# A change to a kernel

A Trainium2 kernel in Tile. Each change is traced through the code before it is run; then its result is given, and at the end why.

## The inputs

From the reference program:

~~~python
D_MODEL = 1024
BATCH = 1
SEQ = 1024
DEPTH = 2
CTX_LEN = 256
GRID_W = 64
N_MIXERS = 3
MIXER_POOL = 0
MIXER_ATTN = 1
MIXER_RET = 2
POOL_WINDOWS = (2, 4, 8, 16)
POOL_GROUP = D_MODEL // 4
ATTN_HEADS = 8
ATTN_KV_HEADS = 2
ATTN_HEAD_DIM = D_MODEL // ATTN_HEADS
ATTN_GROUP = ATTN_HEADS // ATTN_KV_HEADS
Q_BLOCK = 128
ROPE_THETA = 10000.0
RET_HEADS = 4
RET_DK = D_MODEL // RET_HEADS
RET_DV = 2 * D_MODEL // RET_HEADS
RET_CHUNK = 128
D_FF = 2816
CONV_WIDTH = 3
EPS = 1e-6
kernel_name = 'hybrid_pool_gqa_retention_convffn_dit'
_drawn_inputs = setup_inputs
def setup_inputs(seed: int = 0) -> dict:
    key = jax.random.key(seed)
    ks = jax.random.split(key, 22)
    n_pool, n_attn, n_ret = _layer_counts()
    d = D_MODEL
    def nrm(k, shape):
        return jax.random.normal(k, shape, jnp.float32)
    def w(k, shape, fan_in, gain=1.0):
        return nrm(k, shape) * (gain * fan_in ** -0.5)
    def ones_noise(k, shape):
        return 1.0 + 0.05 * nrm(k, shape)
    decay_base = jnp.asarray(np.log(2.0 ** (5 + np.arange(RET_HEADS)) - 1.0).astype(np.float32))
    return {
        'x': nrm(ks[0], (BATCH, SEQ, d)),
        'c': nrm(ks[1], (BATCH, d)),
        'ctx': nrm(ks[2], (BATCH, CTX_LEN, d)),
        'c_ctx': nrm(ks[3], (d,)),
        'ada_w': w(ks[4], (DEPTH, d, 6 * d), d, 0.5),
        'ada_b': 0.01 * nrm(ks[5], (DEPTH, 6 * d)),
        'norm_w': ones_noise(ks[6], (DEPTH, 2, d)),
        'pool_w': w(ks[7], (n_pool, 4, POOL_GROUP, POOL_GROUP), POOL_GROUP),
        'pool_b': 0.01 * nrm(ks[8], (n_pool, d)),
        'pool_scale': ones_noise(ks[9], (n_pool, d)),
        'attn_w_qkv': w(ks[10], (n_attn, d, (ATTN_HEADS + 2 * ATTN_KV_HEADS) * ATTN_HEAD_DIM), d),
        'attn_q_gain': ones_noise(ks[11], (n_attn, ATTN_HEAD_DIM)),
        'attn_k_gain': ones_noise(ks[12], (n_attn, ATTN_HEAD_DIM)),
        'attn_w_o': w(ks[13], (n_attn, ATTN_HEADS * ATTN_HEAD_DIM, d), ATTN_HEADS * ATTN_HEAD_DIM),
        'ret_w_in': w(ks[14], (n_ret, d, 2 * RET_HEADS * RET_DK + 2 * RET_HEADS * RET_DV), d),
        'ret_decay_logit': decay_base[None, None, :] + 0.1 * nrm(ks[15], (n_ret, 2, RET_HEADS)),
        'ret_gn_w': ones_noise(ks[16], (n_ret, RET_HEADS * RET_DV)),
        'ret_w_out': w(ks[17], (n_ret, RET_HEADS * RET_DV, d), RET_HEADS * RET_DV),
        'ffn_w_up': w(ks[18], (DEPTH, d, 2 * D_FF), d),
        'ffn_conv_w': w(ks[19], (DEPTH, CONV_WIDTH, 2 * D_FF), CONV_WIDTH),
        'ffn_conv_b': 0.01 * nrm(ks[20], (DEPTH, 2 * D_FF)),
        'ffn_w_down': w(ks[21], (DEPTH, D_FF, d), D_FF),
    }
def setup_inputs(seed=0):
    import zlib
    import numpy as np
    out = dict(_drawn_inputs(seed))
    spreads = {}
    factors = {'ctx': 8.0,
     'c_ctx': 3.441,
     'ada_b': 3.839,
     'pool_b': 8.0,
     'pool_scale': 3.914,
     'attn_q_gain': 8.0,
     'attn_k_gain': 8.0,
     'ffn_conv_b': 8.0}
    for name, (base, spread) in spreads.items():
        noise = np.random.default_rng([zlib.crc32(name.encode()), seed]).standard_normal(out[name].shape)
        drawn = base * np.exp(spread * noise) if base else spread * noise
        out[name] = __import__('jax').numpy.asarray(drawn.astype(out[name].dtype))
    for name, factor in factors.items():
        out[name] = (out[name] * factor).astype(out[name].dtype)
    return out
~~~

## The kernel

This version passes the check below. Parts that the changes do not touch are left out, as marked.

~~~python
from contextlib import ExitStack
import numpy as np
import concourse.bass as bass
import concourse.tile as tile
from concourse import mybir
from concourse.masks import make_identity
from concourse._compat import with_exitstack
F32 = mybir.dt.float32
F32R = mybir.dt.float32r
AF = mybir.ActivationFunctionType
ALU = mybir.AluOpType
AX = mybir.AxisListType
PSUM = bass.MemoryType.PSUM
DRAM = bass.MemoryType.DRAM
P = 128
# ... lines 16 to 28 left out
GRID_W = 64
# ... lines 30 to 39 left out
def _rope_table():
# ... lines 41 to 43 left out
    row = (pos // GRID_W).astype(np.float32)[:, None] * inv
    col = (pos % GRID_W).astype(np.float32)[:, None] * inv
    t = np.concatenate([np.cos(row), np.cos(col), np.sin(row), np.sin(col)], axis=1)
    return np.ascontiguousarray(t.astype(np.float32))
def _band_table():
# ... lines 49 to 51 left out
    for g, w in enumerate(WINDOWS):
# ... lines 53 to 64 left out
def backbone(ctx: ExitStack, tc: tile.TileContext, io, out: bass.AP):
# ... lines 66 to 76 left out
    cp = ctx.enter_context(tc.tile_pool(name="const", bufs=1))
# ... lines 78 to 84 left out
    mod = cp.tile([P, 2, 6, 2, KT], F32, name="mod")
# ... lines 86 to 93 left out
    def at(kb, *shape, r=False):
        n, o = int(np.prod(shape)), int(round(kb * 1024))
        key = o, n, r
        if key not in placed:
            placed[key] = nc.alloc_sbuf_tensor_at(
                f"a{o}_{n}{'r' if r else ''}", [P, n], F32R if r else F32, offset=arena0 + o).ap()
        v = placed[key]
        if len(shape) == 2:
            v = v.rearrange("p (a b) -> p a b", b=shape[1])
        elif len(shape) == 3:
            v = v.rearrange("p (a b c) -> p a b c", b=shape[1], c=shape[2])
        return v
# ... lines 106 to 144 left out
    def on(t, *fns):
        for fn in fns:
            todo.append((t, len(todo), fn))
# ... lines 148 to 188 left out
    def queue(key, kb, fn):
        loads.append((tenant.get(kb), fn))
# ... lines 191 to 195 left out
    def queue_ada(n, kb):
        def fn():
# ... lines 198 to 200 left out
        queue(n, kb, fn)
# ... lines 202 to 224 left out
    def to_row(src, n, r, ps, stg):
        nc.tensor.transpose(ps[0 : n * KT, 0:P], src, ident)
        nc.vector.tensor_copy(stg[0 : n * KT], ps[0 : n * KT, 0:P])
        nc.sync.dma_start(row_d[r : r + n].rearrange("s (k p) -> (s k) p", p=P), stg[0 : n * KT])
# ... lines 229 to 237 left out
    def turned_rows(row, pt):
        for b in range(2):
            nc.tensor.transpose(pt[:, b * P : (b + 1) * P], row[:, b * P : (b + 1) * P], ident)
        return pt[:, 0:256].rearrange("p (b j r) -> p b j r", b=2, j=4)
    def ada_row(row=None):
        row = arow0() if row is None else row
        nc.vector.tensor_copy(row, bank(7)[:, 0:256])
        arows.append(row)
    arows = []
    def ada_turn(u, pt):
        ptv = turned_rows(arows.pop(), pt)
        bias = adab[0][:, u * 8 : u * 8 + 8].rearrange("p (j b) -> p b j", b=2)
        for s in range(2):
            nc.vector.tensor_tensor(
                out=mod[:, 0, u, s].rearrange("p (j b) -> p b j", b=2), in0=ptv[:, :, :, s], in1=bias, op=ALU.add)
    def scale_cols(l, sub, streams):
        for s in range(streams):
            m = mod[:, l, 3 * sub + 1, s]
# ... lines 256 to 266 left out
    def make_bands():
        o = 0
        for v in (1, 2):
            eng = nc.vector if v == 1 else nc.gpsimd
            eng.tensor_copy(bands[v], bands[0])
            for g, w in enumerate(WINDOWS):
# ... lines 273 to 281 left out
    def window(kt, o, n):
# ... lines 283 to 288 left out
        for i in tiles:
            first = i * P - w // 2 + 1
            a, b = max(first, o), min(i * P + P + w // 2, o + n)
            if a < b:
                parts.append((i, a, b, BOFF[g] - first))
        ps = one()
        for q, (i, a, b, sh) in enumerate(parts):
# ... lines 296 to 299 left out
    def fold_scale(s, kt):
        g, b = divmod(kt, 2)
        hi, lo, a = pwl[s][0][:, g, b], pwl[s][1][:, g, b], mod[:, 0, 1, s, kt : kt + 1]
# ... lines 303 to 306 left out
    def mix_cols():
        for s in range(2):
            nc.vector.tensor_tensor(out=mixa[:, s], in0=mod[:, 0, 2, s], in1=poolscale, op=ALU.mult)
# ... lines 310 to 331 left out
    def shift_a():
        nc.gpsimd.memset(zs, 0.0)
        for s in range(2):
            sh = mod[:, 0, 0, s]
            for g, w in enumerate(WINDOWS):
# ... lines 337 to 366 left out
    tenant.update({kb: "windows" for kb in (112, 116)})
# ... lines 368 to 391 left out
    for q, u in enumerate(units0[:5]):
# ... lines 393 to 409 left out
    for n, i in enumerate((0, 1, 8, 9, 2, 3, 4, 5, 6, 7)):
# ... lines 411 to 414 left out
    for n, i in enumerate((8, 9, 0, 1, 2, 3, 4, 5, 6, 7)):
# ... lines 416 to 432 left out
    def play(pe, acts):
        acts = sorted(acts, key=lambda a: a[0])
        t = n = 0
        for dur, fn in pe:
# ... lines 437 to 439 left out
            fn()
            t += dur
        for _, fn in acts[n:]:
            fn()
# ... lines 444 to 460 left out
    place = {(j, op): slots[4 * j + n] for j in range(2) for n, op in enumerate(PLAIN)}
    place.update({(j, op): slots[(8 * (j - 1) + n) % 12] for j in range(2, NJ) for n, op in enumerate(OPS)})
# ... lines 463 to 525 left out
    def timed(t, gaps, fns):
        return [(t + g, fn) for g, fn in zip(gaps, fns)]
# ... lines 528 to 556 left out
    def queue_up(j):
        for p in range(2):
            def fn(p=p):
# ... lines 560 to 562 left out
            queue((j, p), raw_kb[2 * (j % 2) + p], fn)
# ... lines 564 to 576 left out
    for _, _, fn in sorted(todo, key=lambda e: e[:2]):
        fn()
    def turn_h2(o, kt, pt):
# ... lines 580 to 584 left out
        sc, sh = mod[:, 0, 4, s, kt : kt + 1], mod[:, 0, 3, s, kt : kt + 1]
# ... lines 586 to 611 left out
    ada5_rows = [(0.2, lambda: ada_turn(5, bank(7)[:, 256:512])), (0.1, lambda: to_row(mod[:, 0, 5], 2, 0, bank(7), at(145, P)))]
    pe, end, use = turns[:3], {}, {}
    rest = turns[3:]
    def put(items, j=None, p=None, every=0, also=()):
        also = list(also)
        t0 = span(pe)
        for n, item in enumerate(items):
            pe.append(item)
            if every and rest and n % every == every - 1:
                pe.append(rest.pop(0))
            if also:
                pe.append(also.pop(0))
# ... lines 624 to 656 left out
    acts += [(t_lat + 2 + n, lambda m=m: t0_hi(m)) for n, m in enumerate((1, 0, 2, 3))]
    acts += [(t_lat + 6 + n, lambda m=m: t0_lo(m)) for n, m in enumerate((1, 0, 2, 3))]
    for j, t in ((0, end0), (1, end1)):
        acts += ctx_acts(j, end[j, "Gb"], end[j, "Vb"]) + lat_acts(j, t - 0.7 + 1.3 * j, t - 0.7, t + 4 + 1.2 * j)
    acts += [(t_raw + 0.1 * n, lambda op=op: w0_make(1, op)) for n, op in enumerate(PLAIN)]
    t_made = 0
    for j in range(2, NJ):
        if j < last:
            acts.append((max(t_made, use[j, "a11"][0] - 9) + 0.01, lambda j=j: w0_load(j + 1)))
        for n, op in enumerate(OPS):
# ... lines 667 to 669 left out
            acts.append((t, lambda j=j, op=op: w0_make(j, op)))
# ... lines 671 to 676 left out
    wd0 = Ring((at(a, D, r=True), at(b, D, r=True)) for a, b in ((80, 84), (88, 92), (124, 112), (116, 132)))
    g0_raw = Ring(at(o, 512) for o in (108, 110, 144, 146))
    g0_sp = Ring(hl(o, 512) for o in (120, 137, 64, 68))
    x0_in = Ring(at(o, D) for o in (76, 128))
    g2rows = [at(72, D), at(56, D)]
    dw_raw, dg_raw, d0 = {}, {}, {}
    def d0_wload(n):
        if n < len(seq0):
            dw_raw[n] = raw()
            nc.sync.dma_start(dw_raw[n], io["ffn_w_down"][0, seq0[n][1] * P : (seq0[n][1] + 1) * P])
    def d0_gload(n):
        if n < len(seq0):
            g, f = seq0[n]
            tiles = GROUPS0[g]
            dg_raw[n] = g0_raw()[:, 0 : len(tiles) * P]
            a = 0
            while a < len(tiles):
                m = 1
                while a + m < len(tiles) and tiles[a + m] == tiles[a] + m:
                    m += 1
                nc.sync.dma_start(dg_raw[n][:, a * P : (a + m) * P], g0_d[f][:, tiles[a] * P : (tiles[a] + m) * P])
                a += m
    def d0_split(n):
        if n < len(seq0):
            w, u = dw_raw.pop(n), dg_raw.pop(n)
            ws, gs = wd0(), tuple(x[:, 0 : u.shape[1]] for x in g0_sp())
            split(*gs, u, nc.vector)
            split(*ws, w)
            d0[n] = ws, gs
    def d0_next(n):
        d0_split(n)
        d0_wload(n + 4)
        d0_gload(n + 4)
    def d0_items(n, a):
        g, f = seq0[n]
        i = GROUPS0[g][a]
        def mm(half):
            (wh, wl), (gh, gl) = d0[n]
            c = half * 512
            mm3(bank(BANKS0[i][half]), gh[:, a * P : (a + 1) * P], gl[:, a * P : (a + 1) * P], wh[:, c : c + 512],
                wl[:, c : c + 512], f == 0, f == last)
        return [(T3, lambda half=half: mm(half)) for half in range(2)]
    xin0 = {}
    def x0_get(i):
        xin0[i] = x0_in()
        nc.sync.dma_start(xin0[i], x1_d[i * P : (i + 1) * P])
    def d0_out(i, half):
        c = half * 512
        v = tm(i, c, c + 512)
        nc.vector.tensor_tensor(out=v, in0=bank(BANKS0[i][half]), in1=g2rows[int(i >= NLT)][:, c : c + 512], op=ALU.mult)
        nc.vector.tensor_tensor(out=v, in0=v, in1=xin0[i][:, c : c + 512], op=ALU.add)
    rows = {2: 2, 5: 3}
    accs = [at(32 + 4 * s, D) for s in range(4)] + [at(92, D)]
    arow = [[at(o + 4 * q, D) for q in range(2)] for o in (48, 84)]
    ada_list = [(u, k) for u in range(6) for k in range(KT)]
    ADA0 = 3 * KT
    small = Ring((None,))
    def acc_of(u, s):
        return accs[2 * u + s if u < 2 else 0 if u == 2 else 4]
    def ada_row1(n):
        return arow[n >= ADA0][n % 2]
    def ada_load(n):
        u, k = ada_list[n]
        nc.sync.dma_start(ada_row1(n), ada_w[1, k * P : (k + 1) * P, u * D : (u + 1) * D])
    def ada_op(n):
        u, k = ada_list[n]
        streams = 2 if u < 2 else 1
        def op(s):
            acc, cc, wt = acc_of(u, s), c_t[:, k, s : s + 1], ada_row1(n)
            if n < ADA0 and k == 0:
                nc.vector.tensor_scalar(out=acc, in0=wt, scalar1=cc, scalar2=None, op0=ALU.mult)
            elif n < ADA0:
                nc.vector.scalar_tensor_tensor(out=acc, in0=wt, scalar=cc, in1=acc, op0=ALU.mult, op1=ALU.add)
            else:
                nc.gpsimd.tensor_scalar(out=wt if k else acc, in0=wt, scalar1=cc, scalar2=1.0, op0=ALU.mult, op1=ALU.mult)
            if n >= ADA0 and k:
                return
            if s == streams - 1 and n + 2 not in (ADA0, ADA0 + 1, len(ada_list), len(ada_list) + 1):
                ada_load(n + 2)
        return [lambda s=s: op(s) for s in range(streams)]
# ... lines 757 to 763 stand in the diff
            for s, acc in enumerate(av):
                for j in range(4):
                    nc.tensor.matmul(
                        ps[32 * j : 32 * j + 32], ones[:, s], acc[:, j * 256 : (j + 1) * 256],
                        start=s == 0, stop=s == streams - 1, tile_position=(0, 32 * j))
            nc.vector.tensor_copy(row, ps)
        def turn():
            ptv = turned_rows(row, small())
            for s in range(streams):
                nc.vector.tensor_tensor(out=mod[:, 1, u, s].rearrange("p (j b) -> p b j", b=2), in0=ptv[:, :, :, s],
                                        in1=bias, op=ALU.add)
            if u in (1, 4):
# ... lines 776 to 782 stand in the diff
    wq = {2: hl(0, KT, 512), 0: hl(32, KT, 512), 1: (at(80, KT, 512, r=True), at(64, KT, 512, r=True))}
    h1s = [hl(148, KT, P), hl(96, KT, P)]
    xh_, xf_ = at(104, D), at(108, D)
    kth, ktl = hl(112, KVH, TOK)
    NH = HEADS + KVH
    qks = [at(132 + 5 * q, NH, HD) for q in (2, 0)]
    qtmp, qtmp7 = at(137, NH, HD), at(40, NH, HD)
    vlat, vc = at(TM + 32, NLT, KVH * HD), at(156, NT - NLT, KVH * HD)
    css = [at(158 + 0.5 * q, 2, 64) for q in range(2)]
    wraws = {}
    wq_raw = Ring(at(o, D) for o in (96, 100, 148, 152))
    def wq_load(cg, q):
        wt = (wq_raw if cg == 2 else raw)().rearrange("p (k f) -> p k f", k=2)
        nc.sync.dma_start(wt, w_qkv[:, 2 * q : 2 * q + 2, cg * 512 : (cg + 1) * 512])
        wraws[cg, q] = wt
    def wq_split(cg, q, eng=None):
        hi, lo = (w[:, 2 * q : 2 * q + 2] for w in wq[cg])
        split(hi, lo, wraws.pop((cg, q)), eng)
    def stream(i):
        return int(i >= NLT)
    def norm_a(i, xh):
        nc.scalar.activation(xh, tm(i), AF.Square, accum_out=st[:, 0, i : i + 1])
        rstd_a(st[:, 0, i : i + 1], D, st[:, 2, i : i + 1])
    def norm_b(i, xh):
        rstd_b(st[:, 0, i : i + 1], D, *(st[:, q, i : i + 1] for q in range(1, 4)))
        nc.scalar.activation(xh, tm(i), AF.Copy, scale=st[:, 2, i : i + 1])
    def turn_half(i, l, sub, hf, xh, f, pt, on_act=False):
        s = stream(i)
        for q in range(4):
            nc.tensor.transpose(pt[:, q * P : (q + 1) * P], xh[:, (4 * hf + q) * P : (4 * hf + q + 1) * P], ident)
        for q in range(4):
            kt = 4 * hf + q
            o, sc, sh = (f[:, kt * P : (kt + 1) * P], mod[:, l, 3 * sub + 1, s, kt : kt + 1],
                         mod[:, l, 3 * sub, s, kt : kt + 1])
            if on_act:
                nc.scalar.activation(o, pt[:, q * P : (q + 1) * P], AF.Identity, scale=sc, bias=sh)
            else:
                nc.vector.tensor_scalar(out=o, in0=pt[:, q * P : (q + 1) * P], scalar1=sc, scalar2=sh,
                                        op0=ALU.mult, op1=ALU.add)
    def turn_tile(i, l, sub, xh, f, hi, lo, banks, on_act=False):
        for hf in range(2):
            turn_half(i, l, sub, hf, xh, f, banks(), on_act)
        split(hi, lo, f.rearrange("p (k t) -> p k t", k=KT))
    def prep_a(i):
        if i < NLT:
            nc.sync.dma_start(x2_d[i * P : (i + 1) * P], tm(i))
        norm_a(i, xh_)
    def rope_in(i):
        nc.sync.dma_start(css[i % 2].rearrange("p a b -> p (a b)"), io["rope"][i * P : (i + 1) * P])
    def prep_s(i):
        norm_b(i, xh_)
    def prep_b(i, hf, pt, on_act=False):
        turn_half(i, 1, 0, hf, xh_, xf_, pt, on_act)
        if hf:
            split(*h1s[i % 2], xf_.rearrange("p (k t) -> p k t", k=KT), None if i else nc.vector)
    def prep_items(i, banks, on_act=False):
        return [(0.45, lambda hf=hf: prep_b(i, hf, banks(), on_act)) for hf in range(2)]
    mmb = Ring(bank(b) for b in (4, 0, 1, 2, 3))
    def project(i, cg, bank_=None):
        hh, hlo = h1s[i % 2]
        wh, wl = wq[cg]
        qk = qks[i % 2]
        ps = []
        def mm(k):
            if not k:
                ps.append(mmb() if bank_ is None else bank_)
            mm3(ps[0], hh[:, k], hlo[:, k], wh[:, k], wl[:, k], k == 0, k == KT - 1)
        def evac():
            if cg < 2:
                nc.scalar.copy(qk[:, 4 * cg : 4 * cg + 4].rearrange("p h d -> p (h d)"), ps[0])
            else:
                nc.scalar.copy(qk[:, HEADS:NH].rearrange("p h d -> p (h d)"), ps[0][:, 0:256])
                nc.scalar.copy(vlat[:, i] if i < NLT else vc[:, i - NLT], ps[0][:, 256:512])
        return [(T3, lambda k=k: mm(k)) for k in range(KT)] + [(0, evac)]
    def shape_qk(i, which, part):
        lat = i < NLT
        h0, h1 = (0, HEADS) if which == "q" else (HEADS, NH)
        nh = h1 - h0
        qk = qks[i % 2]
        qv, tmp = qk[:, h0:h1], (qtmp7 if i == NLT - 1 and which == "q" else qtmp)[:, h0:h1]
# ... lines 863 to 911 left out
    def shape_acts(i, which, *times):
        return [(t, lambda p=p: shape_qk(i, which, p)) for p, t in enumerate(times[: 3 if i < NLT else 2])]
# ... lines 914 to 924 left out
    acts += [(base + 60 + n, lambda i=i: x0_get(i)) for n, i in enumerate(outs0[:2])]
    ada_ops = {u: [op for n, e in enumerate(ada_list) if e[0] == u for op in ada_op(n)] for u in range(6)}
# ... lines 927 to 933 left out
    for g, tiles in enumerate(GROUPS0):
# ... lines 935 to 937 left out
        for f in range(end_f):
            n = n0 + f
            acts.append((span(pe) + 2.7 * (n == 1), lambda n=n: d0_next(n + 2)))
            if g == 2 and f == end_f - 1:
                acts.append((span(pe) + 0.01, lambda n=n: d0_next(n + 3)))
# ... lines 943 to 947 left out
        if g == 2:
            tail = span(pe)
            acts.append((tail, lambda: d0_next(n0 + NJ - 1)))
# ... lines 951 to 953 left out
        else:
            for f in range(end_f, NJ):
                acts.append((span(pe) + 1.4 * (f - end_f), lambda n=n0 + f: d0_next(n + 2)))
        for a, i in enumerate(tiles):
# ... lines 958 to 963 left out
    small.n = 0
    acts += [(ta + 8 + 4.5 * n, op) for n, op in enumerate(op for u in range(3) for op in ada_ops[u])]
    acts += [(tb + 3, lambda: setattr(small, "items", [bank(4), bank(5)]))]
    acts += [(tc_ + 3, lambda: setattr(small, "items", [bank(2), bank(3)]))]
    for u, t in enumerate((tb + 12, tb + 60, tc_ + 10)):
        acts += [(t + 9 * n, fn) for n, fn in enumerate(ada_reduce(u))]
# ... lines 970 to 1017 left out
        for o, n in parts:
            mm3(psum[:, par * TOK + o : par * TOK + o + n], qh[:, h], ql[:, h],
                kth[:, kv, o : o + n], ktl[:, kv, o : o + n], True, True)
    def soft_max(u, h):
        par = h % 2
        pb, s_ = probs[(4 * u + h) % len(probs)], stt[:, 4 * (u % 2) + h]
        nc.vector.tensor_scalar(out=pb, in0=psum[:, par * TOK : (par + 1) * TOK], scalar1=-1.0, scalar2=None,
                                op0=ALU.mult, op1=ALU.min, accum_out=s_[:, 0:1])
    def soft_exp(u, h):
        pb, s_ = probs[(4 * u + h) % len(probs)], stt[:, 4 * (u % 2) + h]
        nc.scalar.activation(pb, pb, AF.Exp, scale=-1.0, bias=s_[:, 0:1], accum_out=s_[:, 1:2])
    def soft_div(u, h):
        pb, s_ = probs[(4 * u + h) % len(probs)], stt[:, 4 * (u % 2) + h]
        nc.vector.reciprocal(s_[:, 2:3], s_[:, 1:2])
        nc.gpsimd.tensor_scalar(out=pb, in0=pb, scalar1=s_[:, 2:3], scalar2=1.0, op0=ALU.mult, op1=ALU.mult)
    turned = {}
    def turn_p(n):
        u, k = divmod(n, NT)
        pt = ptb()
        for h in range(NHG):
            nc.tensor.transpose(pt[:, h * P : (h + 1) * P], probs[(4 * u + h) % len(probs)][:, k * P : (k + 1) * P], ident)
        turned[n] = pts()
        split(*turned[n], pt, nc.vector)
    def pv(n):
        u, k = divmod(n, NT)
        i, kv = divmod(u, KVH)
        ph, pl = turned.pop(n)
        mm3(bank(7), vh[:, k, kv * HD : (kv + 1) * HD], vl[:, k, kv * HD : (kv + 1) * HD], ph, pl, k == 0, k == NT - 1)
        if k == NT - 1:
            nc.scalar.copy(tm(i, kv * 512, (kv + 1) * 512), bank(7))
    wos = {}
    def wo_load(k):
        wos[k] = woraw()
        nc.sync.dma_start(wos[k], io["attn_w_o"][0, k * P : (k + 1) * P])
    def wo_split(k):
        split(woh[:, k], wol[:, k], wos.pop(k))
    def v_split(a, b, src):
        split(vh[:, a:b], vl[:, a:b], src, nc.vector)
    LOOK = 3
    TS, TT = 2.5 * T3, 0.44
    i7 = NLT - 1
    p70, p71 = project(i7, 0), project(i7, 1, bank(7))
    pe += project(i7, 2) + [(0.9, lambda: turn_q(i7 - 2, ptb))] + p70 + p71[:7] + [(0.2, lambda: turn_k(i7, ptb()))] + p71[7:]
    ahead = [(0, h) for h in range(NHG)] + [(1, 0), (1, 1)]
    for n, e in enumerate(ahead):
        t = span(pe) + TS
        pe += [(TS, lambda e=e: score(*e))]
        acts += [(t - 0.1, lambda e=e: soft_max(*e))]
        if n < 5:
            acts += [(t, lambda e=e: soft_exp(*e)), (t + 2.4, lambda e=e: soft_div(*e))]
    acts += shape_acts(i7, "k", base + 5.3, base + 6.5, base + 7)
    acts += [(base + 6, lambda: q_split(0)), (base + 11.5, lambda: q_split(1)), (base + 7.5, lambda: v_split(0, NLT, vlat)),
             (base + 14.1, lambda: v_split(NLT, NT, vc)), (base + 16.7, lambda: shape_qk(i7, "q", 0))]
    pe += [(TT, lambda n=n: turn_p(n)) for n in range(LOOK)]
    play(pe, acts)
    osp = [hl(96, KT, P), hl(140, KT, P)]
    grow, g2r, xr = at(104, D), at(128, D), at(148, D)
    def out_split(i):
        split(*osp[i % 2], tm(i).rearrange("p (h t) -> p h t", h=KT))
    def xr_load(i):
        nc.sync.dma_start(xr, x2_d[i * P : (i + 1) * P])
    def out_begin():
        row_in(grow, 2)
        out_split(0)
        xr_load(0)
        nc.scalar.activation(st[:, 3, 0:1], eps, AF.Sqrt)
    heads = {7: 1, 0: 2, 2: 3, 5: 0}
    NTOT = NU * NT
    small.items = ptb.items
    for q in range(2):
        ada_load(ADA0 + q)
    def ada_add(n):
        nc.gpsimd.tensor_tensor(out=accs[4], in0=accs[4], in1=ada_row1(n), op=ALU.add)
        if n + 2 < len(ada_list):
            ada_load(n + 2)
    extra = {}
    slots = [n for n in range(NT, NTOT) if n % NT in (4, 8)]
    for n, t in zip(range(ADA0, len(ada_list)), slots):
        u, k = ada_list[n]
        extra[t] = ada_ops[u][k]
# ... lines 1098 to 1104 stand in the diff
    side[NTOT - NT] = out_begin
    side.update(zip((4, 6, 7, 9, 11, 13), [lambda: shape_qk(i7, "q", 1)] + rope_ops(i7, "q")))
    for n in range(NTOT):
        u, k = divmod(n, NT)
        if n + LOOK < NTOT:
            turn_p(n + LOOK)
        new = []
        if k in heads:
            h = heads[k]
            us = u + (2 if h < 2 else 1)
            if us < NU:
                score(us, h)
                new.append((us, h))
        pv(n)
        for e in pend:
            soft_exp(*e)
        divs, pend = pend, []
        for e in new:
            soft_max(*e)
        for e in divs:
            soft_div(*e)
        pend = new
        if k == 0 and u + 2 < NU:
            q_split(u + 2)
        if n in side:
            side[n]()
        if n in extra:
            extra[n]()
        if u in wo_at and k == 1:
            wo_load(wo_at[u])
        if u in wo_at and k == 6:
            wo_split(wo_at[u])
    h3 = {0: (at(112, KT, 512, r=True), at(0, KT, 512, r=True)), 512: (at(16, KT, 512, r=True), at(152, KT, 512, r=True))}
    xh_ = at(132, D)
    mmb = Ring(bank(b) for b in (0, 1, 2, 3))
    tp = Ring(bank(b) for b in (4, 5, 6, 7))
    def out_half(i, half):
        oh, ol = osp[i % 2]
        ps = mmb()
        c = half * 512
        for k in range(KT):
            mm3(ps, oh[:, k], ol[:, k], woh[:, k, c : c + 512], wol[:, k, c : c + 512], k == 0, k == KT - 1)
        v = tm(i, c, c + 512)
        nc.vector.tensor_tensor(out=v, in0=ps, in1=grow[:, c : c + 512], op=ALU.mult)
        nc.vector.tensor_tensor(out=v, in0=v, in1=xr[:, c : c + 512], op=ALU.add)
    late_lo = []
    def turn3(i):
        f = tm(i)
        for hf in range(2):
            turn_half(i, 1, 1, hf, xh_, f, tp())
        hi, lo = (h[:, :, (i % 4) * P : (i % 4 + 1) * P] for h in h3[i // 4 * 512])
        if i == NLT - 2:
            late_lo.append(lambda: nc.vector.tensor_tensor(
                out=lo, in0=f.rearrange("p (k t) -> p k t", k=KT), in1=hi.bitcast(F32), op=ALU.subtract))
            nc.scalar.copy(hi, f.rearrange("p (k t) -> p k t", k=KT))
        else:
            split(hi, lo, f.rearrange("p (k t) -> p k t", k=KT), nc.vector if i == NLT - 1 else None)
    HK = KT // 2
    g_d = dram.tile([NJ, P, LAT], F32, name="g_d")
    w_up1 = io["ffn_w_up"][1].rearrange("(k p) f -> p k f", p=P)
    raws = Ring(at(o, D) for o in (168, 172, 208, 212))
    sf_early, sf_late = ([at(o, HK, P) for o in q] for q in ((172, 174, 144, 146), (128, 130, 108, 110)))
    gate_w = [hl(16, KT, P), hl(152, KT, P)]
    gate_early = [tuple(at(o, KT, P, r=True) for o in q) for q in ((108, 128), (136, 168))]
    value_early = hl(96, KT, P)
    sum_w = [[hl(o, HK, P) for o in (96, 100, 104, 136, 196)], [hl(o, HK, P) for o in (200, 148, 132, 180, 176)]]
    s1c = [at(140, 512), at(142, 512)]
    vsum, rsum = at(144, 512), at(146, 512)
    cs1 = (at(188, LAT), at(192, LAT))
    tfs = [at(40 + 16 * m, HK, 512) for m in range(4)]
    tsp = [(at(32 + 16 * m, HK, 512, r=True), at(40 + 16 * m, HK, 512, r=True)) for m in range(4)]
    feat = tm_lat.rearrange("p i (k t) -> p i k t", k=KT)
    xs = {1: tuple(h[:, :HK] for h in h3[0]), 2: tuple(h[:, HK:] for h in h3[0]), 3: tuple(h[:, HK:] for h in h3[512]),
          5: tsp[0], 6: tsp[1], 7: tsp[2], 4: tsp[3]}
    wraw = {}
    def w_load(j):
        for part in range(2):
            wraw[j, part] = raws().rearrange("p (k f) -> p k f", k=KT)
            c = part * DFF + j * P
            nc.sync.dma_start(wraw[j, part], w_up1[:, :, c : c + P])
# ... lines 1185 to 1278 left out
    for i in range(NLT):
# ... lines 1280 to 1294 left out
        if i == NLT - 2:
            split(*value_early, wraw[0, 1])
            for fn in w_sums(1)[:2]:
                fn()
    for fn in w_sums(1)[2:]:
        fn()
# ... lines 1301 to 1319 left out
    acts += [(14 + 0.1 * n, lambda m=m, q=q: t_hi(m, q)) for n, (m, q) in enumerate(((1, 0), (0, 0), (1, 1), (0, 1)))]
    acts += [(18.5, lambda: t_lo(1, nc.vector)), (18.6, lambda: t_lo(0, nc.vector))]
    acts += [(18.7, lambda: w_split(1, 3)), (18.8, lambda: w_split(1, 0)), (18.9, lambda: w_load(2)), (20, lambda: w_split(1, 4)), (20.1, lambda: w_split(2, 5))]
    acts += [(19 + 0.1 * n, lambda m=m, q=q: t_hi(m, q)) for n, (m, q) in enumerate(((2, 0), (2, 1), (3, 0), (3, 1)))]
# ... lines 1324 to 1326 left out
    for j in range(2, NJ):
        t = end[j - 2, 4]
        for q in range(4):
            acts.append((t + (5.05 + 0.6 * (q - 2) if j == 2 and q > 1 else 0.3 + 0.01 * q), lambda j=j, q=q: w_sums(j)[q]()))
        for q, which in enumerate((5, 1, 0, 2, 3, 4)):
            if j > 2 or q:
                acts.append((t + 4.4 + 0.6 * q, lambda j=j, which=which: w_split(j, which)))
        if j + 1 < NJ:
            acts.append((t + 0.1, lambda j=j: w_load(j + 1)))
# ... lines 1336 to 1383 left out
    for g, tiles in enumerate(GROUPS):
        m = len(tiles)
        tail = 2 if g < len(GROUPS) - 1 else 4
        for f in range(NJ - tail):
            n = g * NJ + f
            acts.append((t, lambda n=n: (dn_split(n + AHEAD), dn_load(n + AHEAD + 4))))
# ... lines 1390 to 1392 left out
            for q, a in todo_:
                for half in range(2):
                    pe.append((T3, lambda q=q, a=a, half=half: dn_mm(q, a, half)))
# ... lines 1396 to 1398 left out
        for n in range(g * NJ + NJ - tail, g * NJ + NJ):
            acts.append((t + 1.36 * (n % NJ - NJ + tail), lambda n=n: (dn_split(n + AHEAD), dn_load(n + AHEAD + 4))))
        for a, i in enumerate(tiles):
            for half in range(2):
                for n in range(g * NJ + NJ - tail, g * NJ + NJ):
                    pe.append((T3, lambda n=n, a=a, half=half: dn_mm(n, a, half)))
                t = span(pe)
                acts.append((t + 0.05, lambda i=i, half=half: dn_out(i, half)))
# ... lines 1407 to 1428 left out
~~~

## The check

Each version is built for the chip and then run in the instruction-level simulator with its race detector on. The run must end, and the outputs must be finite and agree with the reference within bounds. A version can fail by a data race, a semaphore race, a deadlock, NaN or inf, wrong values, a read of memory that it has not written, or a refusal by the build. The simulator fills memory that was never written with NaN and refuses most reads of bytes that still belong to an earlier tile. Tile gives a tile its slot at its first write; tiles of one tag take their slots in the order in which the code first writes them, while other ready work may be reordered; a deadlock over slots is found when the kernel is built. The race detector takes semaphore waits and drains, with what follows from them, as order. Queue order serves between TensorE's matmuls and transposes, except in the row-tile case below; on another engine it does not order a compute instruction's write after an earlier compute instruction's read, whatever the distance. It also counts as data races, when nothing orders them, two engines on one PSUM bank and 32-partition quadrant, reads included; two matmuls from different row tiles of one tiling mode into one bank and quadrant; and two Pool instructions in which different Q7 cores both read or both write the same 16 partitions, the cores being counted from each operand's start partition. A wait on an engine's compute instruction covers its earlier compute instructions. Most reads of SBUF or PSUM bytes last written under another tensor's name are refused, padding included.

## Change 1, to the kernel above

~~~diff
--- before.py
+++ after.py
@@ -757,7 +757,7 @@
     def ada_reduce(u):
         streams = 2 if u < 2 else 1
         av = [acc_of(u, s) for s in range(streams)]
-        row = av[0][:, 0:256]
+        row = av[0][:, 0:256] if u < 3 else at(136, 256)
         bias = adab[1][:, u * 8 : u * 8 + 8].rearrange("p (j b) -> p b j", b=2)
         def add_up():
             ps = small()[:, 0:256]
@@ -776,7 +776,7 @@
                 scale_cols(1, u // 3, streams)
         r = [add_up, turn]
         if u in rows:
-            r.append(lambda: to_row(mod[:, 1, u, 0], 1, rows[u], small(), av[0][:, 256 : 256 + P]))
+            r.append(lambda: to_row(mod[:, 1, u, 0], 1, rows[u], small(), av[0][:, 256 : 256 + P] if u < 3 else at(147, P)))
         return r
     NQKV = (HEADS + 2 * KVH) * HD
     w_qkv = io["attn_w_qkv"][0].rearrange("(k p) f -> p k f", p=P)
@@ -1098,7 +1098,7 @@
         if k:
             extra[t + 1] = lambda n=n: ada_add(n)
         if k == KT - 1:
-            extra.update({t + 2 + m: fn for m, fn in enumerate(ada_reduce(u))})
+            extra.update({t + 3 + 5 * m: fn for m, fn in enumerate(ada_reduce(u))})
     wo_at = {2: 0, 4: 1, 6: 2, 8: 3, 10: 4, 13: 5, 14: 6, 15: 7}
     pend = [ahead[5]]
     side = {n: lambda i=i, hf=hf: turn_q(i, ptb, (hf,)) for n, i, hf in ((1, i7 - 1, 0), (3, i7 - 1, 1), (16, i7, 0), (19, i7, 1))}
~~~

### Trace

1. Hunks, in order.
Hunk 1, `row = av[0][:, 0:256] if u < 3 else at(136, 256)`: for u = 3, 4, 5 the evacuated row moves from `accs[4]` to bytes 136..137 KiB of the arena.
Hunk 2: the `to_row` staging for u = 5 moves from `av[0][:, 256:384]` to `at(147, P)`, 147..147.5 KiB.
Hunk 3: `add_up`, `turn` and `to_row` run at t+3, t+8, t+13 instead of t+2, t+3, t+4. They are keys of `extra`.

2. Timetable by hand. Eight latent and two context tiles give NT = 10; 8 × 2 units give NTOT = 160. `slots` is 14, 18, 24, 28, ..., 158. ADA0 = 24, so 24 entries take the first 24 slots. Unit 3: k = 0 at 14, k = 7 at 48. Unit 4: k = 0 at 54, k = 1 at 58, k = 7 at 88. Unit 5: k = 0 at 94, k = 7 at 128. The reductions now fall at 51, 56; 91, 96; 131, 136, 141.

3. Does a later assignment overwrite one of these keys? Keys near unit 3 are 48, 49, 51, 54, 56, 58, 59. Near unit 4 they are 88, 89, 91, 94, 96, 98, 99. Past 128 only 129 and the three steps remain, all below 160. No key is lost, and all three functions of unit 5 run.

4. Is the sum complete and unspoiled when `add_up` reads it? `ada_add` for k = 7 is at 49, and the matmul over `acc[:, j * 256 : ...]` is at 51. The next unit's k = 0 writes `accs[4]` on GpSimd at 54, after the read in program order, and Tile orders that write-after-read. Unit 4 is the same: 89, 91, 94. The sum closes.

5. `turn` at 56 now comes after the write of `accs[4]` at 54. With the old row, the transposes would have read unit 4's product. The new `row` is in separate bytes, so hunk 1 answers that. For unit 4, `turn` at 96 reads `at(136, 256)` and unit 5 writes it again only at 131.

6. Who else owns 136..137 KiB? `qks` is `at(132)` and `at(142)`, 5 KiB each, and tile 7 uses `qks[1]`, which is `at(132)`. Its heads 0..7 take 132..136; K heads 8 and 9 take 136..137. Is that K part still wanted at 51? `turn_k(i7, ptb())` runs before the loop. The query steps at n = 4..13 and `turn_q` at 16 and 19 concern query heads, which end at 136. `qtmp` starts at 137. The later `xh_ = at(132, D)` ends at 136, and `gate_early` at 136 comes after the loop. Nothing printed collides.

7. And 147..147.5? `qks[0]` ends at 147. `osp[1] = hl(140, KT, P)` should span 140..148 and so covers it, but `out_begin` at n = 150 splits only tile 0, into `osp[0]`. The staging is written and read at 141; the first split into `osp[1]` comes later, and Tile holds it behind the DMA's read. `xr` starts at 148. The places of `probs`, `pts` and `woraw` are in left-out lines and cannot be settled here.

8. Names and unwritten bytes. The four matmuls fill ps partitions 0..127 in blocks of 32, and `tensor_copy(row, ps)` writes all 256 columns, which `turned_rows` reads under the same key of `placed`. `to_row` with n = 1 writes `stg[0:8]` and the DMA reads exactly `stg[0:8]`. Both new views are F32. The copies are VectorE from PSUM to SBUF, a route the Trainium skill allows (PSUM — Partial Sum Buffer).

9. PSUM: could the wider spacing lose data in a bank shared with `ptb`? Each function takes its own bank by `small()` and evacuates it before returning; nothing is kept in PSUM across the five-step gap. `turn_p` also splits its bank at once. Program order therefore has every reader before the next writer, and Tile serializes the engines on a bank. The order of `small()` calls is unchanged. In `add_up` the four outputs are column tiles (0, 32j) in separate quadrants, so each `start` clears only its own quadrant's bits.

10. Are the results still in time? `row_d` row 3 is written at 141, before `out_begin` at 150, which asks for row 2 only. `mod[:, 1, 3]` and `mod[:, 1, 4]`, finished at 56 and 96, are first used by `turn3` after the loop. `adab[1]` is read at 136 instead of 129 + 2 = 131; the only printed side job that late is `out_begin` at 150.

11. Weighing: no printed fault. The riskiest new access is the row at 136 KiB, held from 51 to 56 beside live attention buffers; `qks = [at(132 + 5 * q, NH, HD) for q in (2, 0)]` with the early `turn_k(i7, ...)` closes the known owner. A hidden tenant at 136 or 147 is the remaining risk. The forecast is a pass.

Verdict before the run: it passes the check (chance of passing: 82 in 100).

### Result

The version passed the check.

## Why change 1 passed

A near version read memory that it had not written, or went out of bounds:

~~~text
RuntimeError: Attempt to read data for sbuf tensor mod_74 (id: 14) accessed memory that's uninitialized
~~~

From that version to this one:

~~~diff
--- before.py
+++ after.py
@@ -1099,5 +1099,5 @@
             extra[t + 1] = lambda n=n: ada_add(n)
         if k == KT - 1:
-            extra.update({t + 2 + 4 * m: fn for m, fn in enumerate(ada_reduce(u))})
+            extra.update({t + 3 + 5 * m: fn for m, fn in enumerate(ada_reduce(u))})
     wo_at = {2: 0, 4: 1, 6: 2, 8: 3, 10: 4, 13: 5, 14: 6, 15: 7}
     pend = [ahead[5]]
~~~

Each key of `extra` holds one function, and a later assignment replaces an earlier one without any message. `slots` keeps n from 10 with n % 10 equal to 4 or 8, so unit 3 runs at 14 to 48, unit 4 at 54 to 88 and unit 5 at 94 to 128. With `t + 3 + 5 * m`, unit 3's `add_up` and `turn` take 51 and 56, unit 4's 91 and 96, and unit 5's three functions 131, 136 and 141. None is a slot or a slot plus one.

The near version's `t + 2 + 4 * m` gave unit 3 the keys 50 and 54. The next pass of the loop then set `extra[54]` to unit 4's first product, so unit 3's `turn` never ran. Unit 4's `turn` at 94 was lost to unit 5 likewise. The columns `mod[:, 1, 3]` and `mod[:, 1, 4]` stayed unwritten, and the run stopped on `mod_74`. The message names no reader; likely it was `turn_half`, called by `turn3`.

The wider gap also puts `turn` at 56, after the product at 54 has overwritten `accs[4]`. `at(136, 256)` for u of 3 and above keeps the reduced row out of that tile. The deciding rule, one function per key with the last assignment winning, comes from the code.

On a chip. No chip run of this version is shown, and a pass in the simulator leaves that open.

The trace in hindsight. The forecast was right. Step 3 decided it: it listed the keys near each unit and found none taken twice; step 5 added why the row had to leave `accs[4]`. The result settles, for the simulator, the doubts left in steps 6 and 7 about a hidden tenant at 136 or 147 KiB, where the places of `probs`, `pts` and `woraw` are not printed. Step 7's extent of `osp[1]` also rested on the left-out `hl`, and step 10's use of row 2 on the left-out `row_in`.

To carry over. When callbacks are stored in a dictionary by computed loop index and their offsets change, list the keys of every unit, the next unit's first slots included, and look for one assigned twice. Then check that a buffer held across the wider gap is not rewritten by the work now between.
